# A change to a kernel

A Trainium2 kernel in raw Bass. Each change is traced through the code before it is run; then its result is given, and at the end why.

## The inputs

From the reference program:

~~~python
D_MODEL = 1024
BATCH = 1
SEQ = 256
DEPTH = 2
N_MIXERS = 2
N_SELF_HEADS = 12
N_MEM_HEADS = 4
HEAD_DIM = 64
SELF_WIDTH = N_SELF_HEADS * HEAD_DIM
MEM_WIDTH = N_MEM_HEADS * HEAD_DIM
MIX_WIDTH = SELF_WIDTH + MEM_WIDTH
N_MEM = 256
D_FF = -(-8 * D_MODEL // (3 * 256)) * 256
FOX_Q_BLOCK = 128
MOBA_BLOCK = 256
MOBA_TOPK = 3
MOBA_Q_CHUNK = 32
N_FOX_LAYERS = (DEPTH + 1) // 2
N_MOBA_LAYERS = DEPTH // 2
FOX_PROJ = 3 * SELF_WIDTH + N_SELF_HEADS + MEM_WIDTH
MOBA_PROJ = 3 * SELF_WIDTH + MEM_WIDTH
NEG = -1e30
RMS_EPS = 1e-6
DEPTH_2 = 1
CHUNK = 64
Q_BLOCK = 128
EPS = 1e-6
MLA_HEADS = 8
QK_NOPE = 64
QK_ROPE = 32
QK_HEAD = QK_NOPE + QK_ROPE
V_HEAD = 64
Q_LORA = 256
KV_LORA = 128
ROPE_THETA = 10000.0
LRU_WIDTH = 1024
LRU_BLOCKS = 8
LRU_BW = LRU_WIDTH // LRU_BLOCKS
CONV_WIDTH = 4
LRU_C = 8.0
PEER_HEADS = 8
N_KEYS = 128
N_EXPERTS = N_KEYS * N_KEYS
PEER_DKEY = 256
PEER_HALF = PEER_DKEY // 2
PEER_TOPK = 16
TOKEN_BLOCK = 128
_drawn_inputs = setup_inputs
def setup_inputs(seed=0):
    out = dict(first_inputs(seed))
    for name, value in second_inputs(seed + 1).items():
        if name != "x":
            out[name + "_2"] = value
    return out
def setup_inputs(seed=0):
    import zlib
    import numpy as np
    out = dict(_drawn_inputs(seed))
    spreads = {}
    factors = {'norm_mix': 3.374,
     'norm_mem': 8.0,
     'b_ada_2': 2.693,
     'norm1_g_2': 8.0,
     'q_a_norm_g_2': 8.0,
     'kv_a_norm_g_2': 8.0,
     'q_norm_g_2': 8.0,
     'k_norm_g_2': 8.0,
     'conv_b_2': 5.206,
     'b_rg_2': 30.474,
     'b_ig_2': 21.498,
     'norm2_g_2': 44.634}
    for name, (base, spread) in spreads.items():
        noise = np.random.default_rng([zlib.crc32(name.encode()), seed]).standard_normal(out[name].shape)
        drawn = base * np.exp(spread * noise) if base else spread * noise
        out[name] = __import__('jax').numpy.asarray(drawn.astype(out[name].dtype))
    for name, factor in factors.items():
        out[name] = (out[name] * factor).astype(out[name].dtype)
    return out
~~~

## The kernel

This version passes the check below. Parts that the changes do not touch are left out, as marked.

~~~python
from contextlib import ExitStack
import numpy as np
import concourse.bass as bass
from concourse import mybir
P = 128
T = 256
NB = T // P
D = 1024
KC = D // P
FF = 2816
NF = FF // P
HEADS = 12
ITEMS = 32
DH = 64
QKH = 96
# ... lines 16 to 58 left out
    order = []
    for layer in range(2):
        at, gate = LAYER_AT[layer], 1 - layer
        first = {"q": at + 4 + gate, "k": at + 10 + gate, "v": at + 16 + gate, "qm": at + 22 + gate, "wo": at + 24 + gate}
        order += list(range(at, at + 4 + gate))
        order += [first[kind] + c for kind, c, _ in FUSED]
        order += list(range(at + PROJ_UNITS[layer], at + PROJ_UNITS[layer] + 3 * NF))
    order += list(range(LAT_AT, WA_AT))
    order += [WA_AT + 3 * pair for pair in range(4)]
    order += [WA_AT + 3 * pair + 1 + o for pair in range(4) for o in range(2)]
    order += list(range(WO2_AT, N_UNITS))
    return order
def tile_banks(layer):
    names = [("km", 0), ("km", 1), ("vm", 1)] + [("gate", 0)] * (1 - layer)
    names += [(kind, c) for kind, c, _ in FUSED if kind != "v" or c % 2]
    return {name: a % 4 for a, name in enumerate(names)}
def second_banks():
    names = [("lat", 0), ("lat", 1), ("lat", 2)] + [("lx", c) for c in range(KC)]
    names += [("uq", a) for a in range(4)] + [("ukv", a) for a in range(4)]
    names += [("gate", c) for c in range(KC)] + [("lru", c) for c in range(KC)]
    for c in range(16):
        names.append(("merge", c))
        if c < 4:
            names += [("qk", 2 * c), ("qk", 2 * c + 1)]
    names += [(kind, c) for kind in ("wa", "wl", "wo") for c in range(KC)]
    return {name: a % 4 for a, name in enumerate(names)}
def group_steps():
    steps, at = [], 0
    for _, _, k in FUSED:
        steps.append(at if k else None)
        at += k
    return steps
QUERY_AT = (2, 6)
EARLY_ROWS = 4
SCORES_AT = 8
NATURAL_AT = (2, 4, 6, 8)
GATE_AT = (10, 12)
LAT_AT = sum(LAYER_TILES) + 2 * PAIRS + 2 * (KC + 3 * NF)
LX_AT = LAT_AT + 3
GATE2_AT = LX_AT + KC
MERGE_AT = GATE2_AT + KC
WA_AT = MERGE_AT + 16
WL_AT = WA_AT + 4
WO2_AT = WL_AT + KC
SPLIT_UNITS = WO2_AT + KC
N_UNITS = SPLIT_UNITS + 16
SIDE = 10
N_UNITS += N_UNITS % DMAU
GROUP_FROM = 4
LATE_GROUPS = 5
LX_TAKEN = sum(LAYER_TILES) + 3
LATENT_TAKEN = LX_TAKEN + KC + 1 + 8
RGIG_TAKEN = LATENT_TAKEN + KC + KC
QUERIES_FROM = RGIG_TAKEN + 16 + 8
SCORES_FROM = QUERIES_FROM + 3
FINAL_TAKEN = SCORES_FROM + 8 * 3 + 4 + 2
COLS = {}
_at = 0
for _name, _n in (("norm_mix0", 8), ("norm_mix1", 8), ("norm_mem0", 8), ("norm_mem1", 8), ("norm_ffn0", 8),
                  ("norm_ffn1", 8), ("norm_final", 8), ("norm1", 8), ("norm2", 8), ("q_a", 2), ("kv_a", 1),
                  ("conv_w", 32), ("conv_b", 8), ("b_rg", 8), ("b_ig", 8), ("lam", 8), ("b_ada", 48),
                  ("b_f", 1)):
    COLS[_name] = _at
    _at += _n
N_COLS = _at
CONST = {}
_at = 0
for _name, _n in (("ident", P), ("ones", T), ("causal", T), ("chunked", T), ("dist", T),
                  ("pick", HEADS * P), ("iota", 16), ("freq", 16)):
    CONST[_name] = _at
    _at += _n
N_CONST = _at
def two_blocks(nc, wstream, x_t, mem_t, cols, const, head_gains, c_rows, positions, w_krope, w_uq, w_ukv,
               w_rg, w_ig, sub_keys, w_ada, expert_u, expert_v, out):
    with ExitStack() as ctx:
        def sb(name, shape, dt=F32):
            return ctx.enter_context(nc.sbuf_tensor(name, shape, dt))
        def beneath(name, shape):
            with nc.sbuf_tensor(name, shape, F32R) as t:
                return [t[:, a] for a in range(shape[1])]
        def sem(name):
            return ctx.enter_context(nc.semaphore(name))
        ring = sb("ring", [P, RING * D])
        X = sb("X", [P, KC, T])
        X2L, = beneath("x2_lo", [P, 1, KC, T])
        XN = sb("XN", [P, KC, T])
        rope_split, = beneath("rope_split", [P, 1, 2, KC, ROPE])
        WKRH, WKRL = rope_split[:, 0], rope_split[:, 1]
        WKR = rope_split
        MEM = sb("MEM", [P, KC, T])
        RECH, = beneath("rec_hi", [P, 1, KC, T])
        SQ = sb("SQ", [P, KC, T])
        attn_split, = beneath("attn_split", [P, 1, 4, KC, T])
        YL, YH = attn_split[:, 2], attn_split[:, 3]
        wide_splits = attn_split[:, 0].rearrange("p c t -> p (c t)")
        MEML, MEMH = beneath("mem_split", [P, 2, KC, T])
        xg_split, = beneath("xg_split", [P, 1, 4 * KC * T])
        XGH = xg_split[:, 4096:4096 + KC * (T + 2)].rearrange("p (c t) -> p c t", c=KC)
        XGL = attn_split[:, 0]
        attn = sb("attn", [P, 4 * KC * T])
        QT = attn[:, 0:2048].rearrange("p (c t) -> p c t", c=KC)
        KT = attn[:, 4096:6144].rearrange("p (c t) -> p c t", c=KC)
        V = attn[:, 6144:8192].rearrange("p (b e) -> p b e", b=NB)
        HT = attn[:, 2048:4096].rearrange("p (c t) -> p c t", c=KC)
        HH = MEMH
        early_splits = beneath("early_splits", [P, 2, 2 * D])
        late_f32r, = beneath("late_f32r", [P, 1, 4, KC, T])
# ... lines 166 to 191 left out
        latw = sb("latw", [P, 2 * MH * QKH + MH * 128])
# ... lines 193 to 195 left out
        gains = sb("gains", [P, 2, QKH])
# ... lines 197 to 199 left out
        wuq = latw[:, 0:2 * MH * QKH].rearrange("p (k e) -> p k e", k=2)
        wukv = latw[:, 2 * MH * QKH:]
# ... lines 202 to 265 left out
        PS = ctx.enter_context(nc.psum_tensor("PS", [P, 8, 512], F32))
# ... lines 267 to 282 left out
        tile_for = {"act": sem("tile_for_act"), "vec": sem("tile_for_vec"), "res": sem("tile_for_residual"),
                    "std": sem("sum_for_std")}
        took = {"act": sem("act_took"), "vec": sem("vec_took"), "res": x_updated, "std": sem("std_ready")}
# ... lines 286 to 325 left out
        def counts():
            awaited, made = {}, {}
            def due(s, k=1):
                awaited[s.name] = awaited.get(s.name, 0) + k
                return awaited[s.name]
            def one(s, k=1):
                made[s.name] = made.get(s.name, 0) + k
                return 1
            def own(s):
                return made[s.name]
# ... lines 336 to 469 left out
        def _(pe):
            due, one, own = counts()
            free = {}
            made = {"act": 0, "vec": 0, "res": 0, "std": 0}
# ... lines 474 to 477 left out
            def handed(bank, by):
                made[by] += 1
                free[bank] = (took[by], made[by])
# ... lines 481 to 487 left out
            def tile_T(bank, by, src, waits=None):
# ... lines 489 to 496 left out
                mm.then_inc(tile_for[by], handed(bank, by))
# ... lines 498 to 506 left out
                for k in range(KC):
                    pe.matmul(out, lo_of(u)[:, k * P:(k + 1) * P], xh[:, k, :], start=False, stop=False)
                for k in range(KC):
                    if lo_waits is not None:
                        pe.wait_ge(lo_waits, due(lo_waits))
                    mm = pe.matmul(out, hi_of(u)[:, k * P:(k + 1) * P], xl[:, k, :], start=False, stop=(k == KC - 1))
                return mm
            def proj(bank, u, x, waits=(None, None)):
                begin(bank)
                mm = split_T(PS[:, bank, 0:T], u, None, x[0], x[1], *waits)
                mm.then_inc(tile_for["act"], handed(bank, "act"))
            def pair_half(bank, u, half, x):
                if half == 0:
                    begin(bank)
                xh, xl = x
                pe.wait_ge(hi_ready, u + 1)
                pe.wait_ge(units_begun, u + 1)
                for b in range(NB):
                    for q in range(4):
                        k = 4 * half + q
                        whi, wlo = (w[:, q * T:(q + 1) * T] for w in (hi_of(u), lo_of(u)))
                        for x, w in ((xh, whi), (xh, wlo), (xl, whi)):
                            first = b == 0 and q == 0 and w is whi and x is xh
                            mm = pe.matmul(PS[:, bank, b * T:(b + 1) * T], x[:, k, b * P:(b + 1) * P], w,
                                           start=first and half == 0, stop=(k == KC - 1 and x is xl), skip_group_check=True)
                            if first:
                                mm.then_inc(split_begun, 1)
                if half:
                    mm.then_inc(tile_for["act"], handed(bank, "act"))
            def norm_sum(bank, src, chunks, k=None, units=ones[:, 0:P]):
                begin(bank)
                for c in range(chunks):
                    if k is None:
                        pe.wait_ge(squared, due(squared))
                    mm = pe.matmul(PS[:, bank, 0:T], units, src[:, c, :], start=(c == 0), stop=(c == chunks - 1))
                mm.then_inc(tile_for["std"], handed(bank, "std"))
            def chunk_sum(bank):
                pe.wait_ge(summed, due(summed, KC - 1))
                begin(bank)
                pe.matmul(PS[:, bank, 0:T], ones[:, 0:P], SQ[:, 0, :], start=True, stop=True).then_inc(
                    tile_for["std"], handed(bank, "std"))
            def keep_busy(times, bank=6):
                for _ in range(times):
                    pe.matmul(PS[:, bank, 0:T], ident, ones, start=True, stop=True)
            def transpose_tile(bank, by, parts):
                begin(bank)
                for q, (src, m, n) in enumerate(parts):
                    mm = pe.transpose(PS[0:n, bank, q * P:q * P + m], src, ident[0:m, 0:m])
                mm.then_inc(tile_for[by], handed(bank, by))
            def group_scores(layer, g):
                pair, b = groups[layer][g]
# ... lines 558 to 563 stand in the diff
                    else:
                        pe.wait_ge(masked, masks_by(layer, g - 1))
                fox = layer == 0 and pair < 6
                rows = [slice(DH * hh, DH * hh + DH) if layer < 2 else slice(0, QKH) for hh in range(2)]
                for hh, r in enumerate(rows):
                    c = pair if layer < 2 else 2 * pair + hh
                    mm = pe.matmul(PS[:, 4 + hh, 0:nk], QT[r, c, b * P:(b + 1) * P], KT[r, c, 0:nk],
                                   start=True, stop=not fox)
                    if not fox:
                        mm.then_inc(scores_ready, 1)
                for hh, r in enumerate(rows):
                    if fox:
                        c0 = CONST["pick"] + (2 * pair + hh) * P
                        mm = pe.matmul(PS[:, 4 + hh, 0:nk], con[r, c0:c0 + P], FT[r, 0:nk], start=False, stop=True)
                        mm.then_inc(scores_ready, 1)
            def group_turn(layer, g):
                pair, b = groups[layer][g]
                nk, base = keys_of(pair, b), group_base[layer]
                pe.wait_ge(p_ready, base + g + 1)
                if g >= 1:
                    pe.wait_ge(pt_copied, base + g)
                out, probs = halves(6, nk), two(PR, g, nk)
                for hh in range(2):
                    for kc in range(nk // P):
                        mm = pe.transpose(out[:, hh, kc * P:(kc + 1) * P], probs[:, hh, kc * P:(kc + 1) * P], ident)
                mm.then_inc(pt_ready, 1)
            def group_values(layer, g):
                pair, b = groups[layer][g]
                nk, base = keys_of(pair, b), group_base[layer]
                pe.wait_ge(pt_copied, base + g + 1)
                if g >= 1:
                    pe.wait_ge(heads_lo, base + g)
                nkc, turned = nk // P, two(PT, g, nk)
                for hh in range(2):
                    h = 2 * pair + hh
                    for kc in range(nkc):
                        mm = pe.matmul(PS[DH * hh:DH * hh + DH, 7, 0:P], V[:, kc, h * DH:(h + 1) * DH],
                                       turned[:, hh, kc * P:(kc + 1) * P], start=(kc == 0), stop=(kc == nkc - 1))
                mm.then_inc(pv_done, 1)
            def attend(layer, now, before, earlier):
                if now is not None:
                    group_scores(layer, now)
                if earlier is not None:
                    group_values(layer, earlier)
                if before is not None:
                    group_turn(layer, before)
            def out_part(bank, u, chunks, first=False, last=False, signal=False):
                pe.wait_ge(hi_ready, u + 1)
                for w, heads in ((hi_of(u), HH), (lo_of(u), HH), (hi_of(u), HL)):
                    if first is False:
                        pe.wait_ge(units_begun, u + 1)
# ... lines 615 to 622 left out
            def first_block(layer):
# ... lines 624 to 628 left out
                taken["km", 0] = made["act"]
# ... lines 630 to 632 left out
                taken["km", 1] = made["act"]
                pair_half(bank["vm", 1], at + 2, 0, mem)
                pair_half(bank["vm", 1], at + 3, 1, mem)
                taken["vm", 0] = made["act"]
# ... lines 637 to 643 left out
                for s, (kind, c, _) in enumerate(FUSED[:-KC]):
# ... lines 645 to 650 left out
                    taken[kind, c] = made["act"]
# ... lines 652 to 658 left out
                    if layer == 0 and (kind, c) == ("v", 0):
# ... lines 660 to 663 left out
                        mm.then_inc(tile_for["vec"], handed(FQ_BANK, "vec"))
# ... lines 665 to 683 left out
                for c in range(HELD + 1):
                    mm = out_part(bank["wo", c], out_at + c, PAIR_ORDER[7 if c < HELD else EARLY:], last=True, signal=c > 0)
                    mm.then_inc(tile_for["res"], handed(bank["wo", c], "res"))
                for c in range(HELD + 1, KC):
# ... lines 688 to 690 left out
                    mm.then_inc(tile_for["res"], handed(bank["wo", c], "res"))
            def feed_forward(layer):
# ... lines 693 to 728 left out
                for by in made:
                    pe.wait_ge(took[by], made[by])
# ... lines 731 to 745 left out
                made["res"] += KC
# ... lines 747 to 810 left out
            free[4] = (rs_copied, 1)
            free[5] = (rs_copied, 2)
            x2 = (X2H, X2L)
            for c in range(KC):
                proj(bank["lx", c], LX_AT + c, x2, (xh_ready, xl_ready) if c == 0 else (None, None))
                if c == 0:
                    pe.wait_ge(rope_hi, 1)
                    pe.wait_ge(rope_lo, 1)
                for b in range(NB):
                    at = 2 * b * ROPE
                    pe.matmul(PS[:, ROPE_BANK, at:at + 2 * ROPE].rearrange("p (s e) -> p s e", s=2),
                              X2H[:, c, b * P:(b + 1) * P], WKR[:, :, c, :],
                              start=b == 0 and c == 0, stop=False, skip_group_check=True)
                    mm = pe.matmul(PS[:, ROPE_BANK, at:at + ROPE], X2L[:, c, b * P:(b + 1) * P], WKRH[:, c, :],
                                   start=False, stop=c == KC - 1, skip_group_check=True)
                if c == KC - 1:
                    mm.then_inc(tile_for["act"], handed(ROPE_BANK, "act"))
                if c == 3:
                    pe.wait_ge(squared, due(squared, 3))
                    norm_sum(4, SQ, 2, k=0)
                    norm_sum(5, SQ[:, 2:3, :], 1, k=0)
            pe.wait_ge(lora_normed, due(lora_normed, 3))
            pe.wait_ge(latent_loaded, 16 * 4)
            for b in range(NB):
                for g in range(2):
                    at = bank["uq", 2 * b + g]
                    begin(at)
                    for k in range(2):
                        mm = pe.matmul(PS[:, at, 0:384], HT[:, 3 + k, b * P:(b + 1) * P],
                                       wuq[:, k, g * 384:(g + 1) * 384], start=(k == 0), stop=(k == 1))
                    mm.then_inc(tile_for["act"], handed(at, "act"))
            for b in range(NB):
                for g in range(2):
                    at = bank["ukv", 2 * b + g]
                    begin(at)
                    mm = pe.matmul(PS[:, at, 0:512], HT[:, 5, b * P:(b + 1) * P], wukv[:, g * 512:(g + 1) * 512],
                                   start=True, stop=True)
                    mm.then_inc(tile_for["act"], handed(at, "act"))
            for c in range(KC):
                proj(bank["gate", c], GATE2_AT + c, x2)
            for c in range(KC):
                at = bank["lru", c]
                pe.wait_ge(conv_ready, due(conv_ready))
                begin(at)
                pe.matmul(PS[:, at, 0:T], wrg[:, c, :], XC[:, c, :], start=True, stop=True)
                mm = pe.matmul(PS[:, at, T:2 * T], wig[:, c, :], XC[:, c, :], start=True, stop=True)
                mm.then_inc(tile_for["act"], handed(at, "act"))
            before, earlier = None, None
            for c in range(16):
                proj(bank["merge", c], MERGE_AT + c, x2)
# ... lines 861 to 870 stand in the diff
            pe.wait_ge(heads_lo, group_base[2] + len(groups[2]))
            for j in range(4):
                u = WA_AT + j
                for o in range(2):
                    at = bank["wa", 2 * j + o]
                    begin(at)
                    if o == 0:
                        pe.wait_ge(hi_ready, u + 1)
                        pe.wait_ge(units_begun, u + 1)
                    for q, (w, low) in enumerate(((hi_of(u), 0), (lo_of(u), 0), (hi_of(u), 4))):
                        for k in range(4):
                            mm = pe.matmul(PS[:, at, 0:T], w[:, (4 * o + k) * P:(4 * o + k + 1) * P], MEMH[:, low + k, :],
                                           start=q == 0 and k == 0, stop=q == 2 and k == 3)
                            if o == 0 and q == 0 and k == 0:
                                mm.then_inc(split_begun, 1)
                    mm.then_inc(tile_for["vec"], handed(at, "vec"))
            for c in range(KC):
                at, u = bank["wl", c], WL_AT + c
                begin(at)
                mm = split_T(PS[:, at, 0:T], u, None, RECH, RECL, *((rech_ready, recl_ready) if c == 0 else (None, None)))
                mm.then_inc(tile_for["vec"], handed(at, "vec"))
            for c in range(KC):
                at, u = bank["wo", c], WO2_AT + c
                begin(at)
                mm = split_T(PS[:, at, 0:T], u, None, YH, YL, *((yh_ready, yl_ready) if c == 0 else (None, None)))
                mm.then_inc(tile_for["res"], handed(at, "res"))
            unit[0] = SPLIT_UNITS
            due(normed, 5 * KC)
            def key_scores(h, bank, blocks=range(NB)):
                begin(bank)
                for b in blocks:
                    for q in range(2):
                        j = 2 * h + q
                        mm = pe.matmul(PS[:, bank, b * T + q * NKEYS:b * T + (q + 1) * NKEYS],
                                       QQ[j][:, b * P:(b + 1) * P], subk[:, j, :], start=True, stop=True)
                mm.then_inc(tile_for["act"], handed(bank, "act"))
            def query(j):
                at = 2 + j % 2
                begin(at)
                if j < SIDE:
                    pe.wait_ge(query_landed[j // 2], 16 * 2)
                    w = side[j]
                else:
                    u = SPLIT_UNITS + j - SIDE
                    pe.wait_ge(unit_landed[u % RING], 16 * (u // RING + 1))
                    w = raw(u)
                for k in range(KC):
                    mm = pe.matmul(PS[:, at, 0:T], w[:, k * P:(k + 1) * P], XN[:, k, :], start=(k == 0), stop=(k == KC - 1))
                mm.then_inc(tile_for["act"], handed(at, "act"))
            def early_query(j, b):
# ... lines 921 to 931 left out
                return made["act"]
            def scores_of(h):
                pe.wait_ge(took["act"], made["act"])
# ... lines 935 to 959 left out
            pe.wait_ge(took["act"], taken)
# ... lines 961 to 967 left out
            pe.wait_ge(took["act"], taken)
            key_scores(0, 6, range(1, 2))
            pe.wait_ge(took["act"], taken + 2)
# ... lines 971 to 976 left out
            pe.wait_ge(took["act"], taken)
# ... lines 978 to 1000 left out
            for k in range(EXPK):
# ... lines 1002 to 1008 left out
                if k in GATE_AT:
# ... lines 1010 to 1013 left out
                    mm.then_inc(tile_for["act"], handed(4 + g, "act"))
# ... lines 1015 to 1018 left out
        def _(act):
# ... lines 1020 to 1031 left out
            def std(bank, width, dst=RS):
                act.wait_ge(tile_for["std"], due(tile_for["std"]))
                act.activation(dst[:], PS[:, bank, 0:T], ACT.Sqrt, bias=EPS, scale=1.0 / width).then_inc(took["std"], 1)
# ... lines 1035 to 1046 left out
            def take(dst, src, func=ACT.Copy, **kw):
                act.wait_ge(tile_for["act"], due(tile_for["act"]))
                act.activation(dst, src, func, **kw).then_inc(took["act"], one(took["act"]))
# ... lines 1050 to 1072 left out
            def forget_gate():
                act.wait_ge(took["act"], own(took["act"]))
# ... lines 1075 to 1082 left out
            def first_block(layer):
# ... lines 1084 to 1089 left out
                take(KT[:, 6, :], tile("km", 0))
# ... lines 1091 to 1096 left out
                take(KT[:, 7, :], tile("km", 1))
# ... lines 1098 to 1100 left out
                take(V[:, :, 768:D], value_tile("vm", 1))
                split_hi(at + 5)
                if layer == 0:
                    split_hi(at + 6)
                    take(FY[:], tile("gate", 0), ACT.Identity, bias=colv("b_f"))
                before, earlier, earliest = None, None, None
                for s, (kind, c, _) in enumerate(FUSED[:-KC]):
# ... lines 1108 to 1116 left out
                    if kind == "q":
                        take(QT[:, c, :], tile("q", c), scale=DH ** -0.5)
                    elif kind == "qm":
                        take(QT[:, 6 + c, :], tile("qm", c), scale=DH ** -0.5)
                    elif kind == "k":
                        take(KT[:, c, :], tile("k", c))
                    elif c % 2:
                        take(V[:, :, (c // 2) * T:(c // 2 + 1) * T], value_tile("v", c))
# ... lines 1125 to 1238 left out
            for c in range(3):
                act.wait_ge(lat_scaled, c + 1)
                act.activation(HT[:, c, :], HT[:, c, :], ACT.Identity, bias=lat_shift[:, c:c + 1]).then_inc(
                    took["act"], one(took["act"]))
            act.wait_ge(took["act"], own(took["act"]))
            squares(HT, chunks=3)
            for c in range(KC):
                split_hi(LX_AT + c + 2)
                act.wait_ge(tile_for["act"], due(tile_for["act"]))
                act.activation(XC[:, c, :], PS[:, bank["lx", c], 0:T], ACT.Identity, scale=colv("conv_w", 24 + c),
                               bias=colv("conv_b", c))
                act.activation(LX[:, c, 3:3 + T], PS[:, bank["lx", c], 0:T], ACT.Copy).then_inc(took["act"], one(took["act"]))
# ... lines 1251 to 1255 left out
                if c == 3:
                    std(4, 2 * P)
                    std(5, P, RM)
            take(KR[:, :, :, :], PS[:, ROPE_BANK, 0:2 * NB * ROPE].rearrange("p (b s e) -> p b s e", b=NB, s=2))
            for b in range(NB):
                for g in range(2):
                    take(QKN[:, b, g * 384:(g + 1) * 384], PS[:, bank["uq", 2 * b + g], 0:384])
            for b in range(NB):
                for g in range(2):
                    src = PS[:, bank["ukv", 2 * b + g], 0:512].rearrange("p (h e) -> p h e", h=4)
                    act.wait_ge(tile_for["act"], due(tile_for["act"]))
                    act.activation(QKN[:, 2 + b, g * 384:(g + 1) * 384].rearrange("p (h e) -> p h e", h=4)[:, :, 0:NOPE],
                                   src[:, :, 0:NOPE], ACT.Copy)
                    act.activation(V[:, b, g * T:(g + 1) * T].rearrange("p (h e) -> p h e", h=4),
                                            src[:, :, NOPE:P], ACT.Copy).then_inc(took["act"], one(took["act"]))
            act.wait_ge(took["act"], own(took["act"]))
            act.activation(soft[:, 0:768], QKN[:, 0, :], ACT.Square).then_inc(qk_squared, 1)
            for c in range(KC):
                split_hi(GATE2_AT + c + 2)
                take(LG[:, c, :], PS[:, bank["gate", c], 0:T], ACT.Gelu_apprx_tanh)
                if c < 3:
                    if c:
                        act.wait_ge(krope_set, c)
                    act.activation(soft[:, (c + 1) * 768:(c + 2) * 768], QKN[:, c + 1, :], ACT.Square).then_inc(qk_squared, 1)
                if c == 5:
                    for q in range(4):
                        act.wait_ge(hsq_ready, due(hsq_ready))
                        act.activation(hs8[:, q, 8:16], hs8[:, q, 0:8], ACT.Sqrt, bias=EPS,
                                       scale=1.0 / QKH).then_inc(hstd_ready, 1)
            for c in range(KC):
                act.wait_ge(tile_for["act"], due(tile_for["act"]))
                act.activation(SQ[:, c, :], PS[:, bank["lru", c], 0:T], ACT.Sigmoid, bias=colv("b_rg", c))
                act.activation(MEM[:, c, :], PS[:, bank["lru", c], T:2 * T], ACT.Sigmoid,
                               bias=colv("b_ig", c)).then_inc(took["act"], one(took["act"]))
            act.wait_ge(took["act"], own(took["act"]))
            act.wait_ge(sp_ready, due(sp_ready))
            def decays(chunks):
                for c in chunks:
                    act.activation(TH[:, c, :], SQ[:, c, :], ACT.Tanh, scale=spl[:, 2, c:c + 1])
                    act.activation(SQ[:, c, :], SQ[:, c, :], ACT.Exp,
                                   scale=spl[:, 3, c:c + 1]).then_inc(decay_ready, one(decay_ready))
            before, earlier, earliest = None, None, None
            for c in range(16):
                if before is not None:
                    group_exps(2, before)
                if earlier is not None:
                    group_turned(2, earlier)
                if earliest is not None:
                    group_heads(2, earliest)
                if c < 4:
                    decays((2 * c, 2 * c + 1))
# ... lines 1307 to 1315 stand in the diff
                if c >= 9:
                    act.wait_ge(rec_ready, due(rec_ready))
                    act.activation(RECH[:, c - 9, :], XC[:, c - 9, :], ACT.Copy).then_inc(rech_ready, 1)
                now = c - LATE_GROUPS if LATE_GROUPS <= c < LATE_GROUPS + len(groups[2]) else None
                before, earlier, earliest = now, before, earlier
            act.wait_ge(rec_ready, due(rec_ready))
            act.activation(RECH[:, KC - 1, :], XC[:, KC - 1, :], ACT.Copy).then_inc(rech_ready, 1)
            for j in range(4):
                split_hi(WA_AT + j + 2)
            for c in range(KC):
                split_hi(WL_AT + c + 2)
                act.wait_ge(y_ready, due(y_ready))
                act.activation(YH[:, c, :], Y[:, c, :], ACT.Copy).then_inc(yh_ready, 1)
            early_table(ACT.Sqrt)
            split_hi(WO2_AT + 2)
            for c in range(KC):
                if c < KC - 1:
                    split_hi(WO2_AT + c + 3)
                act.wait_ge(x_updated, due(x_updated))
                act.activation(SQ[:, c, :], X[:, c, :], ACT.Square).then_inc(residual_squared, 1)
                act.activation(XU[:, c, :, 0:P], X[:, c, :].rearrange("p (b t) -> p b t", b=NB), ACT.Copy,
                               scale=gs2[:, c:c + 1]).then_inc(gained, 1)
            std(7, D)
            def take_query(j):
                take(QQ[j], PS[:, 2 + j % 2, 0:T])
            def take_scores(h):
                take(S[:, h * 512:(h + 1) * 512], PS[:, 6 + h % 2, :])
            def exp_best(n):
                par = n % 2
                act.wait_ge(best_ready, n + 1)
                act.activation(gexp[:, par, 0:EXPK], best2[:, par, :], ACT.Exp, bias=gexp[:, par, 17:18],
                               accum_out=gexp[:, par, 16:17]).then_inc(gexp_ready, 1)
            def weight(i):
                n, k = i // EXPK, i % EXPK
                s = i % 8
                act.wait_ge(dot_ready, i + 1)
                act.activation(gel[:, s:s + 1], dot[:, n % 2, k:k + 1], ACT.Gelu_apprx_tanh).then_inc(gelu_ready, 1)
                if k == 0:
                    act.wait_ge(prob_ready, n + 1)
                act.wait_ge(gelu_ready, i + 1)
                act.activation(wts[:, s:s + 1], gel[:, s:s + 1], ACT.Copy, scale=prob[:, n % 2, k:k + 1]).then_inc(w_ready, 1)
                if i >= 8:
                    act.wait_ge(row_used, i - 7)
                act.wait_ge(w_ready, i + 1)
                act.activation(DIAG[:, i % 8, :], ident, ACT.Copy, scale=wts[:, s:s + 1]).then_inc(diag_ready, 1)
            def shift_query(j, cols, at):
                act.wait_ge(query_scaled, at)
                act.activation(QQ[j][:, cols], QQ[j][:, cols], ACT.Identity,
                               bias=query_shift[:, j:j + 1]).then_inc(took["act"], one(took["act"]))
            for j in range(2):
                shift_query(j, slice(0, P), j + 1)
            take(S[:, 0:T], PS[:, 6, 0:T])
# ... lines 1368 to 1375 left out
            take(S[:, T:2 * T], PS[:, 6, T:2 * T])
# ... lines 1377 to 1383 left out
            for n in range(GROUPS):
                for k in range(EXPK):
# ... lines 1386 to 1391 left out
                    if n == 8 and k - 1 in NATURAL_AT:
                        q = NATURAL_AT.index(k - 1)
                        take(XNAT[:, q // 2, (q % 2) * 512:(q % 2 + 1) * 512], PS[:, 4 + q % 2, :])
                    if n == 8 and k - 1 in GATE_AT:
                        g = GATE_AT.index(k - 1)
                        take(G2[:, g * 512:(g + 1) * 512], PS[:, 4 + g, :])
# ... lines 1398 to 1402 left out
        def _(ve):
            due, one, own = counts()
            slopes = [2.0 ** (-8.0 * (h + 1) / HEADS) for h in range(HEADS)]
            def invert_rms(dst=RS):
                ve.wait_ge(took["std"], due(took["std"]))
# ... lines 1408 to 1471 left out
            def first_block(layer):
# ... lines 1473 to 1484 left out
                for s, (kind, c, _) in enumerate(FUSED[:-KC]):
# ... lines 1486 to 1505 left out
                    if layer == 0 and (kind, c) == ("v", 1):
                        ve.wait_ge(tile_for["vec"], due(tile_for["vec"]))
                        ve.tensor_copy(FQ[:], PS[:, FQ_BANK, 0:T]).then_inc(took["vec"], one(took["vec"]))
                        ve.wait_ge(took["vec"], own(took["vec"]))
# ... lines 1510 to 1542 left out
                for c in range(KC):
                    ve.wait_ge(tile_for["res"], due(tile_for["res"]))
# ... lines 1545 to 1714 left out
            def conv(chunks):
                for c in chunks:
                    ve.wait_ge(took["act"], LX_TAKEN + c + 1)
# ... lines 1718 to 1729 left out
            def head_scale(s):
# ... lines 1731 to 1735 left out
                if s < 2:
                    ve.tensor_scalar(hs8[:, s, 0:8], hs8[:, s, 8:16], QKH ** -0.5, None, ALU.mult).then_inc(vec_step, one(vec_step))
                    ve.tensor_tensor(t[:, :, NOPE:QKH], t[:, :, NOPE:QKH], gains[:, 0, NOPE:QKH].unsqueeze(1).to_broadcast([P, MH, ROPE]),
                                     ALU.mult).then_inc(vec_step, one(vec_step))
                else:
                    ve.tensor_tensor(t, t, hs8[:, s, 8:16].unsqueeze(2).to_broadcast([P, MH, QKH]), ALU.mult).then_inc(vec_step, one(vec_step))
                    ve.wait_ge(vec_step, own(vec_step))
                    ve.tensor_tensor(t, t, gains[:, 1, :].unsqueeze(1).to_broadcast([P, MH, QKH]), ALU.mult).then_inc(vec_step, one(vec_step))
                ve.wait_ge(vec_step, own(vec_step))
                t1, t2 = t[:, :, NOPE:NOPE + 16], t[:, :, NOPE + 16:QKH]
# ... lines 1746 to 1817 left out
                    scale_latent(1)
            scale_latent(2)
            split_lo(LAT_AT + 4)
            ve.wait_ge(rs_copied, 2)
            for c in range(KC):
                ve.scalar_tensor_tensor(X[:, c, :], X[:, c, :], col[:, COLS["norm_final"] + c:COLS["norm_final"] + c + 1], RS[:],
                                        ALU.mult, ALU.mult).then_inc(vec_step, one(vec_step))
                if c == 3:
                    split_lo(LX_AT + 2)
            for c in range(KC):
                ve.memset(LX[:, c, 0:3], 0.0).then_inc(vec_step, one(vec_step))
            ve.wait_ge(vec_step, own(vec_step))
            for c in range(1, KC):
                split_lo(LX_AT + c + 2)
                if c == 4:
                    invert_rms()
                    for k in range(2):
                        ve.scalar_tensor_tensor(HT[:, 3 + k, :], HT[:, k, :], colv("q_a", k), RS[:],
                                                ALU.mult, ALU.mult).then_inc(lora_normed, one(lora_normed))
                    invert_rms(RM)
                    ve.scalar_tensor_tensor(HT[:, 5, :], HT[:, 2, :], colv("kv_a"), RM[:],
                                            ALU.mult, ALU.mult).then_inc(lora_normed, one(lora_normed))
                if c > 4:
                    conv((c - 5,))
            conv((3, 4, 5, 6))
            for c in range(KC):
                split_lo(GATE2_AT + c + 2)
                if c == 0:
                    ve.wait_ge(took["act"], LATENT_TAKEN)
                    for b in range(NB):
                        ve.tensor_tensor(QKN[:, 2 + b, :].rearrange("p (h e) -> p h e", h=MH)[:, :, NOPE:QKH],
                                         KR[:, b, 0, :].unsqueeze(1).to_broadcast([P, MH, ROPE]),
                                         KR[:, b, 1, :].unsqueeze(1).to_broadcast([P, MH, ROPE]),
                                         ALU.add).then_inc(krope_set, one(krope_set))
                if c == 0:
                    conv((7,))
                if c < 4:
                    head_norms(c)
                if c == 4:
                    ve.wait_ge(hsq_ready, own(hsq_ready))
                if c == 6:
                    ve.wait_ge(trig_ready, due(trig_ready))
                    head_scale(0)
                if c == 7:
                    head_scale(1)
            head_scale(2)
            def recurrence_lo(chunks):
                for q in chunks:
                    ve.wait_ge(rech_ready, due(rech_ready))
                    ve.tensor_tensor(RECL[:, q, :], XC[:, q, :], RECH[:, q, :].bitcast(F32), ALU.subtract).then_inc(recl_ready, 1)
            before, earlier, earliest = None, None, None
# ... lines 1869 to 1874 stand in the diff
                    group_normalise(2, before)
                if earliest is not None:
                    group_low(2, earliest)
                if c == 0:
                    head_scale(3)
                if c == 1:
                    ve.wait_ge(took["act"], RGIG_TAKEN)
                if 1 <= c <= 4:
                    q = slice(2 * (c - 1), 2 * c)
                    ve.wait_ge(decay_ready, 2 * c)
                    ve.tensor_tensor(HT[:, q, :], SQ[:, q, :], SQ[:, q, :], ALU.mult).then_inc(vec_step, one(vec_step))
                    ve.wait_ge(vec_step, own(vec_step))
                    ve.scalar_tensor_tensor(TH[:, q, :], HT[:, q, :], 1.0, TH[:, q, :], ALU.add, ALU.mult).then_inc(
                        one_m_ready, one(one_m_ready))
                if 4 <= c < 4 + 4:
                    q = slice(2 * (c - 4), 2 * (c - 4) + 2)
                    ve.tensor_tensor(MEM[:, q, :], MEM[:, q, :], XC[:, q, :], ALU.mult).then_inc(vec_step, one(vec_step))
                if c == 8:
                    ve.wait_ge(root_ready, due(root_ready))
                if c >= 8:
                    q = c - 8
                    if c == 8:
                        ve.wait_ge(vec_step, own(vec_step))
                    ve.tensor_tensor(MEM[:, q, :], MEM[:, q, :], TH[:, q, :], ALU.mult).then_inc(vec_step, one(vec_step))
                    ve.wait_ge(vec_step, own(vec_step))
                    ve.tensor_tensor_scan(TH[:, q, :], SQ[:, q, :], MEM[:, q, :], 0.0, ALU.mult, ALU.add).then_inc(vec_step, one(vec_step))
                    ve.wait_ge(vec_step, own(vec_step))
                    ve.tensor_tensor(XC[:, q, :], TH[:, q, :], LG[:, q, :], ALU.mult).then_inc(rec_ready, one(rec_ready))
                if c >= 13:
                    recurrence_lo(range(2 * (c - 13), 2 * (c - 13) + 2))
                now = c - LATE_GROUPS if LATE_GROUPS <= c < LATE_GROUPS + len(groups[2]) else None
                before, earlier, earliest = now, before, earlier
            split_lo(WA_AT + 1)
            for j in range(4):
                split_lo(WA_AT + j + 2)
                if j in (1, 2):
                    recurrence_lo((5 + j,))
                for q in range(2 * j, 2 * j + 2):
                    ve.wait_ge(tile_for["vec"], due(tile_for["vec"]))
                    ve.scalar_tensor_tensor(Y[:, q, :], MG[q], 1.0, PS[:, bank["wa", q], 0:T],
                                            ALU.add, ALU.mult).then_inc(took["vec"], one(took["vec"]))
            for c in range(KC):
                ve.wait_ge(tile_for["vec"], due(tile_for["vec"]))
                ve.scalar_tensor_tensor(SC[:, c % 2, :], MG[8 + c], 1.0, PS[:, bank["wl", c], 0:T],
                                        ALU.add, ALU.mult).then_inc(took["vec"], one(took["vec"]))
                ve.wait_ge(took["vec"], own(took["vec"]))
                ve.tensor_tensor(Y[:, c, :], Y[:, c, :], SC[:, c % 2, :], ALU.add).then_inc(y_ready, one(y_ready))
                split_lo(WL_AT + c + 2)
                ve.wait_ge(yh_ready, due(yh_ready))
                ve.tensor_tensor(YL[:, c, :], Y[:, c, :], YH[:, c, :].bitcast(F32), ALU.subtract).then_inc(yl_ready, 1)
            for c in range(KC):
                split_lo(WO2_AT + c + 2)
                ve.wait_ge(tile_for["res"], due(tile_for["res"]))
# ... lines 1928 to 1935 left out
            ve.wait_ge(took["std"], due(took["std"]))
# ... lines 1937 to 2068 left out
            ve.wait_ge(took["act"], QUERIES_FROM + 3)
# ... lines 2070 to 2074 left out
            for n in range(GROUPS):
# ... lines 2076 to 2079 left out
                for k in range(EXPK):
# ... lines 2081 to 2086 left out
                    if n == 0 and 3 <= k < 9:
                        if k == 3:
                            ve.wait_ge(took["act"], SCORES_FROM + 3 * 2)
                        for q in range(3 * (k - 3), min(3 * (k - 2), EXPK)):
                            top_part(1, q)
                    elif n == 0 and k >= 9:
                        if k == 9:
                            ve.wait_ge(took["act"], SCORES_FROM + 3 * 3)
                        for q in range(3 * (k - 9), min(3 * (k - 8), EXPK)):
                            top_part(2, q)
                    elif n and n + 2 < GROUPS:
                        if n < 6 and k == 0:
                            ve.wait_ge(took["act"], SCORES_FROM + 3 * (n + 3))
# ... lines 2100 to 2105 left out
                    if n == 9 and k == 8:
                        ve.wait_ge(took["act"], FINAL_TAKEN)
# ... lines 2108 to 2129 left out
    for layer in range(2):
# ... lines 2131 to 2176 left out
def kernel(**inputs):
# ... lines 2178 to 2185 left out
    arrays = {
# ... lines 2187 to 2191 left out
        "head_gains": np.broadcast_to(np.stack([n["q_norm_g_2"][0], n["k_norm_g_2"][0]]), (P, 2, QKH)),
# ... lines 2193 to 2195 left out
        "w_uq": n["w_uq_2"][0].reshape(2, P, MH * QKH).transpose(1, 0, 2),
# ... lines 2197 to 2211 left out
~~~

## The check

Each version is built for the chip and then run in the instruction-level simulator with its race detector on. The run must end, and the outputs must be finite and agree with the reference within bounds. A version can fail by a data race, a semaphore race, a deadlock, NaN or inf, wrong values, a read of memory that it has not written, or a refusal by the build. The simulator fills memory that was never written with NaN and refuses most reads of bytes that still belong to an earlier tile.

## Change 1, to the kernel above

~~~diff
--- before.py
+++ after.py
@@ -109,7 +109,7 @@
 LX_TAKEN = sum(LAYER_TILES) + 3
 LATENT_TAKEN = LX_TAKEN + KC + 1 + 8
 RGIG_TAKEN = LATENT_TAKEN + KC + KC
-QUERIES_FROM = RGIG_TAKEN + 16 + 8
+QUERIES_FROM = RGIG_TAKEN + 16 + 4
 SCORES_FROM = QUERIES_FROM + 3
 FINAL_TAKEN = SCORES_FROM + 8 * 3 + 4 + 2
 COLS = {}
@@ -558,6 +558,8 @@
                 nk, base = keys_of(pair, b), group_base[layer]
                 if g % 2 == 0:
                     pe.wait_ge(took["act"], pair_taken[layer, pair])
+                if layer == 2 and g == 4:
+                    pe.wait_ge(took["vec"], late_taken)
                 if g >= 1:
                     if layer < 2 and g - 1 < MEM_GROUPS:
                         pe.wait_ge(exp_done, base + g)
@@ -861,10 +863,11 @@
                 if c < 4:
                     pe.wait_ge(qk_normed, due(qk_normed))
                     for g in range(2):
-                        transpose_tile(bank["qk", 2 * c + g], "act",
+                        transpose_tile(bank["qk", 2 * c + g], ("act", "vec")[g],
                                        [(QKN[:, c, (4 * g + h) * QKH:(4 * g + h + 1) * QKH], P, QKH) for h in range(4)])
                     for pair in range(4):
                         pair_taken[2, pair] = made["act"]
+                    late_taken = made["vec"]
                 now = c - LATE_GROUPS if LATE_GROUPS <= c < LATE_GROUPS + len(groups[2]) else None
                 attend(2, now, before, earlier)
                 before, earlier = now, before
@@ -1307,9 +1310,8 @@
                 split_hi(MERGE_AT + c + 2)
                 take(MG[c], PS[:, bank["merge", c], 0:T], ACT.Tanh, scale=0.5)
                 if c < 4:
-                    for g in range(2):
-                        take((QT if c < 2 else KT)[0:QKH, 4 * g:4 * g + 4, (c % 2) * P:(c % 2 + 1) * P],
-                             PS[0:QKH, bank["qk", 2 * c + g], 0:512].rearrange("p (h e) -> p h e", h=4))
+                    take((QT if c < 2 else KT)[0:QKH, 0:4, (c % 2) * P:(c % 2 + 1) * P],
+                         PS[0:QKH, bank["qk", 2 * c], 0:512].rearrange("p (h e) -> p h e", h=4))
                 if c == 4:
                     act.wait_ge(one_m_ready, 4)
                     act.activation(TH[:, :, :], TH[:, :, :], ACT.Sqrt).then_inc(root_ready, 1)
@@ -1869,6 +1871,11 @@
             for c in range(16):
                 if before is not None:
                     group_tops(2, before)
+                if 1 <= c <= 4:
+                    ve.wait_ge(tile_for["vec"], due(tile_for["vec"]))
+                    ve.tensor_copy((QT if c < 3 else KT)[0:QKH, 4:8, ((c - 1) % 2) * P:((c - 1) % 2 + 1) * P],
+                                   PS[0:QKH, bank["qk", 2 * c - 1], 0:512].rearrange("p (h e) -> p h e", h=4)).then_inc(
+                        took["vec"], one(took["vec"]))
                 if c:
                     split_lo(MERGE_AT + c + 1)
                 if before is not None:
~~~

### Trace

1. The diff, hunk by hunk.
 - `QUERIES_FROM` falls by 4, and `SCORES_FROM` and `FINAL_TAKEN`, derived from it, fall with it.
 - `group_scores` gains a PE wait on `took["vec"]` at layer 2, g = 4.
 - The PE merge loop hands the odd `qk` tiles to "vec" and records `late_taken`.
 - The ACT merge loop takes only the even `qk` tile, heads 0:4 of QT/KT.
 - The vector merge loop gains a `tensor_copy` at c = 1..4 from bank `qk 2c-1` to heads 4:8 of QT/KT.

2. Does the ACT count still match `QUERIES_FROM`? After `RGIG_TAKEN` the ACT loop makes 16 takes of `MG[c]` and, for c = 0..3, one take per trip instead of two: 16 + 4. The constant is now `RGIG_TAKEN + 16 + 4`. The merge loop's other ACT increments printed here go to `root_ready`, `rech_ready` and `decay_ready`. PE's `made["act"]` rises by 16 + 4 as well, since `handed(bank, by)` counts by name. The constants agree. `RGIG_TAKEN` counts only takes before this loop and rightly stays.

3. Do the vec tiles pair up in order? PE's printed increments of `tile_for["vec"]` are FQ in layer 0, then qk 1, 3, 5, 7 at c = 0..3, then eight wa and eight wl. The vector engine awaits FQ, then one tile at each of c = 1..4, then wa, then wl, each through `due(tile_for["vec"])`. Each copy increments `took["vec"]` by `one(...)`, so the later `own(took["vec"])` in the wl loop includes the four. `tile_for["vec"]` rises only from PE, whose matmuls complete in program order, so value n means tile n. A wait with a literal count on `took["vec"]` in the omitted lines cannot be checked; none is printed.

4. Are the copy's indices right?
 - c = 1: QT, offset (0)*P, bank qk 1, the odd tile of PE trip 0.
 - c = 2: QT, offset P, bank qk 3.
 - c = 3: `QT if c < 3 else KT` gives KT, offset 0, bank qk 5.
 - c = 4: KT, offset P, bank qk 7.

 The removed code had QT for trips 0 and 1, KT for 2 and 3, and heads 4g..4g+4. With g = 1 that is 4:8, the same placement. The source is `[96, 4, 128]` from 512 columns, and the destination is `[96, 4, 128]`. PSUM is declared F32, and one PSUM input on the vector engine is legal. The shapes match.

5. Bank reuse. `second_banks` rotates over four banks, in the order m0 q0 q1 m1 q2 q3 m2 q4 q5 m3 q6 q7 m4 m5 m6 m7.
 - q1 is position 2, and m2 at position 6 reuses its bank.
 - q3 (5) is reused by m3 (9).
 - q5 (8) is reused by m4 (12).
 - q7 (11) is reused by m7 (15).

 `handed` stores `(took["vec"], n)` in `free` for these banks. `begin` is left out, but each tile calls it before writing and `free` is keyed by bank with the semaphore inside. ACT reads other banks meanwhile: each of its tiles is in its own bank until taken. That leaves no two engines in one bank × quadrant, which the Trainium skill's PSUM page makes an error.

6. Can the loop close on itself? The vector engine waits at the top of trip c for PE trip c-1.
 - PE trip 0 needs the low half of `MERGE_AT`. The gate loop's `split_lo(GATE2_AT + c + 2)` reaches `GATE2_AT + 9`, which is `MERGE_AT + 1`, so it exists. Trip 0 also needs the first `qk_normed`; `head_scale(0)` ran earlier.
 - Middle: vector trip 3 waits for q5 in PE trip 2. m2 needs the low half of `MERGE_AT+2`, split at vector trip 1, and q1's bank, copied at trip 1. Both come before.
 - Last: vector trip 4 waits for q7 in PE trip 3. m3 needs `MERGE_AT+3`, split at trip 2, and q3's bank, copied at trip 2. q6 and q7 need the banks of m2 and q4, both taken by ACT at its trip 2. The fourth normalised part comes from `head_scale(3)` at vector trip 0.

 On ACT, trips 0..3 hold no printed wait on anything the vector engine does after its delayed copy. Trip 4 waits for `one_m_ready` 4, made in vector trip 4 after its copy, which depends only on PE trip 3. ACT's `decays` for trip c precede its takes, so the vector wait `decay_ready, 2*c` is fed. No cycle appears.

7. Are the new QT/KT writes ordered with readers? Group g at trip c = 5 + g reads `QT[r, 2*pair+hh]`. Heads 0..3 are pairs 0 and 1; heads 4..7 are pairs 2 and 3. `pair_taken[2, pair]` ends as `made["act"]` after q6, covering the ACT halves. `late_taken`, last assigned at c = 3, counts all four vector copies and is waited for at g = 4, PE trip 9. That closes it if `groups[2]` runs pair by pair in ascending order. The list is left out, but the wait at `g % 2 == 0` shows two groups per pair, and the loop has eight groups. `late_taken` is a local of the enclosing PE function, bound at trip 0, and `layer == 2` guards the use, so no unbound name arises.

8. What did those bytes hold before? QT is `attn` 0:2048 and overlaps `attn_split[:, 0]`; KT overlaps `attn_split[:, 2]`. An older reader on PE precedes the transposes in PE order, and the vector copy waits for their completion. Older ACT work is ordered through LATENT_TAKEN, which the vector engine already awaited, and through PE's bank waits. Later, `YL` reuses KT's bytes on the vector engine itself, behind tiles that PE issues after the attention. Names omitted from the listing that might alias heads 4:8 between the ACT time and one trip later cannot be judged.

9. Did ACT lose an order it needed? Its removed wait followed the odd transposes of trip c. The next `take(MG[c+1])` waits for a PE increment issued after them, so QKN's readers are finished there. The last group, trip 3, is followed by m4 in the same way.

10. Weighing. Counts, indices, banks and waits agree on the printed lines, and no fault is met. The riskiest access is PE's read of heads 4..7 in QT/KT, closed by `pe.wait_ge(took["vec"], late_taken)`. What remains open is the unseen order of `groups[2]`, any literal vec count and the left-out names of step 8 that might alias heads 4:8. The forecast is that the version passes.

Verdict before the run: it passes the check (chance of passing: 88 in 100).

### Result

The version passed the check. It also gave the right result on a Trainium2 chip.

## Why change 1 passed

A near version deadlocked:

~~~text
DeadlockException: Deadlock detected!
simulate(): machine quiescent with 29 timeline(s) still parked — deadlock:
  core 0 I-10411: parked on SemWait { wait: SyncWait { sync_type: semaphore, id: 207, ant_name: Some("best_ready"), wait_mode: sem_ge_imm, wait_value: Some(1), wait_reg: None }, receive_overhead_ns: 8 }
  core 0 I-14262: parked on SemWait { wait: SyncWait { sync_type: semaphore, id: 132, ant_name: Some("act_took"), wait_mode: sem_ge_imm, wait_value: Some(104), wait_reg: None }, receive_overhead_ns: 7 }
[cut]
~~~

From that version to this one:

~~~diff
--- before.py
+++ after.py
@@ -110,5 +110,5 @@
 LATENT_TAKEN = LX_TAKEN + KC + 1 + 8
 RGIG_TAKEN = LATENT_TAKEN + KC + KC
-QUERIES_FROM = RGIG_TAKEN + 16 + 8
+QUERIES_FROM = RGIG_TAKEN + 16 + 4
 SCORES_FROM = QUERIES_FROM + 3
 FINAL_TAKEN = SCORES_FROM + 8 * 3 + 4 + 2
~~~

`QUERIES_FROM` is the place most easily broken. It is a hand-written count of ACT's increments of `took["act"]`. After `RGIG_TAKEN`, the merge loop now makes 16 takes into `MG[c]` and, for `c < 4`, one take of the even `qk` tile per trip: 20. The old loop over `g` made 16 + 8 = 24. The other four tiles now signal `took["vec"]`. The changed line reads `RGIG_TAKEN + 16 + 4`, so literal waits such as `ve.wait_ge(took["act"], QUERIES_FROM + 3)` name values that ACT reaches.

The near version differs only in keeping `+ 8`. Each wait built on that constant then asked for four increments too many. Its message shows one timeline parked on `act_took` for 104 and another on `best_ready` for 1. The latter matches ACT's `act.wait_ge(best_ready, n + 1)` at n = 0. The 104 wait is likely the vector engine's `QUERIES_FROM + 3` or a left-out wait near it: ACT waits for the best scores, and their producer waits for takes that ACT has not made. The message does not name the engines.

The deciding rule comes from the code: a literal `wait_ge` target must not exceed the increments that the producer can make while the waiter is parked. The version itself passed in the simulator and on the chip.

The trace in hindsight. Step 2 decided it: 16 takes plus four is 20 against the former 24, and the constant fell by the same 4. That is exactly the line in which the deadlocked version differs. Step 7 assumed the order of `groups[2]` and inferred two groups per pair from the printed wait at `g % 2 == 0`. Step 5 rested on the left-out body of `begin`, and step 8 left aliasing names open. The pass settles the doubts about literal counts, group order and aliasing for the simulated run. The right result on the chip shows only that no harm appeared there.

To carry over. When a tile's evacuation moves from one engine to another, recount each hand-written total of the old engine's semaphore, because waits derived from that constant can otherwise ask for increments that are no longer made.
